# A change to a kernel

A Trainium2 kernel in Tile. Each change is traced through the code before it is run; then its result is given, and at the end why.

## The inputs

From the reference program:

~~~python
D_MODEL = 1024
BATCH = 1
SEQ = 512
DEPTH = 1
MOBA_HEADS = 8
MOBA_HEAD_DIM = 64
MOBA_WIDTH = MOBA_HEADS * MOBA_HEAD_DIM
MOBA_BLOCK = 256
MOBA_TOPK = 3
MOBA_QCHUNK = 128
HGRN_HEADS = 4
HGRN_KDIM = 128
HGRN_VDIM = 128
HGRN_WIDTH = HGRN_HEADS * HGRN_VDIM
HGRN_CHUNK = 64
LOG_DECAY_MASK = -1e4
EXP_CLIP = 30.0
REL_BUCKETS = 32
REL_MAX_DIST = 2048
PLE_DIM = 256
RMS_EPS = 1e-6
NEG_INF = -1e30
IN_COLS = (MOBA_WIDTH,) * 4 + (HGRN_HEADS * HGRN_KDIM,) * 2 + (HGRN_WIDTH,) * 2 + (D_MODEL,) * 2
IN_WIDTH = sum(IN_COLS)
kernel_name = 'hybrid_moba_hgrn2_gated_merge'
_drawn_inputs = setup_inputs
def setup_inputs(seed: int = 0) -> dict:
    key = jax.random.key(seed)
    ks = jax.random.split(key, 14)
    f32 = jnp.float32
    nrm = lambda k, shp: jax.random.normal(k, shp, f32)
    return {
        'x': nrm(ks[0], (BATCH, SEQ, D_MODEL)),
        'p': nrm(ks[1], (DEPTH, BATCH, SEQ, PLE_DIM)),
        'norm_gain': 1.0 + 0.05 * nrm(ks[2], (DEPTH, D_MODEL)),
        'w_in': nrm(ks[3], (DEPTH, D_MODEL, IN_WIDTH)) * D_MODEL ** -0.5,
        'q_norm_gain': 1.0 + 0.05 * nrm(ks[4], (DEPTH, MOBA_HEAD_DIM)),
        'k_norm_gain': 1.0 + 0.05 * nrm(ks[5], (DEPTH, MOBA_HEAD_DIM)),
        'rel_bias': 0.5 * nrm(ks[6], (REL_BUCKETS, MOBA_HEADS)),
        'hgrn_lb_logits': 0.1 * nrm(ks[7], (DEPTH, HGRN_HEADS * HGRN_KDIM)),
        'hgrn_out_gain': 1.0 + 0.05 * nrm(ks[8], (DEPTH, HGRN_WIDTH)),
        'w_up_a': nrm(ks[9], (DEPTH, MOBA_WIDTH, D_MODEL)) * MOBA_WIDTH ** -0.5,
        'w_up_b': nrm(ks[10], (DEPTH, HGRN_WIDTH, D_MODEL)) * HGRN_WIDTH ** -0.5,
        'w_out': nrm(ks[11], (DEPTH, D_MODEL, D_MODEL)) * D_MODEL ** -0.5,
        'w_ple': nrm(ks[12], (DEPTH, PLE_DIM, D_MODEL)) * PLE_DIM ** -0.5,
        'w_ple_gate': nrm(ks[13], (DEPTH, D_MODEL, D_MODEL)) * D_MODEL ** -0.5,
    }
def setup_inputs(seed=0):
    import zlib
    import numpy as np
    out = dict(_drawn_inputs(seed))
    spreads = {}
    factors = {'q_norm_gain': 8.0, 'k_norm_gain': 8.0, 'rel_bias': 3.077, 'hgrn_out_gain': 4.29}
    for name, (base, spread) in spreads.items():
        noise = np.random.default_rng([zlib.crc32(name.encode()), seed]).standard_normal(out[name].shape)
        drawn = base * np.exp(spread * noise) if base else spread * noise
        out[name] = jnp.asarray(drawn.astype(out[name].dtype))
    for name, factor in factors.items():
        out[name] = (out[name] * factor).astype(out[name].dtype)
    return out
~~~

## The kernel

This version passes the check below. Parts that the changes do not touch are left out, as marked.

~~~python
import math
from contextlib import ExitStack
import numpy as np
import concourse.bass as bass
import concourse.tile as tile
from concourse import mybir
from concourse._compat import with_exitstack
from concourse.masks import make_identity
F32 = mybir.dt.float32
R = mybir.dt.float32r
I32 = mybir.dt.int32
AF = mybir.ActivationFunctionType
OP = mybir.AluOpType
AX = mybir.AxisListType
S = 512
D = 1024
KD = D // 128
NT = S // 128
HEADS = 8
HPAIRS = 4
GH = 4
PLE = 256
# ... lines 23 to 41 stand in the diff
FIRST = {mybir.EngineType.Activation, mybir.EngineType.DVE, mybir.EngineType.SP}
NSMALL = 18
@with_exitstack
def hybrid_layer_kernel(
    ctx: ExitStack,
    tc: tile.TileContext,
    xT: bass.AP,
    xhead: bass.AP,
    pT: bass.AP,
    smalls: bass.AP,
    ed: bass.AP,
    masks: bass.AP,
    w_tok: bass.AP,
    w_tr: bass.AP,
    w_up: bass.AP,
    w_o: bass.AP,
    w_g: bass.AP,
    w_p: bass.AP,
    out: bass.AP,
):
    nc = tc.nc
    V, A, G, PE = nc.vector, nc.scalar, nc.gpsimd, nc.tensor
    cst = ctx.enter_context(tc.tile_pool(name="cst", bufs=1))
    sb = ctx.enter_context(tc.tile_pool(name="sb", bufs=1))
# ... lines 66 to 72 stand in the diff
        return psum.tile([128, 512], F32, tag=tag, bufs={"mm": 3, "g": 2, "a": 3}[tag], name=name)
    now = [0.0]
    sides = []
    done = set()
    def spawn(gen, after=0.0):
        sides.append([now[0] + after, gen])
    def run_due():
        again = True
        while again:
            again = False
            for s_ in list(sides):
                w = s_[0]
# ... lines 85 to 87 left out
                elif w > now[0]:
                    continue
                again = True
                try:
                    y = next(s_[1])
                    s_[0] = y if callable(y) else now[0] + y
                except StopIteration:
                    sides.remove(s_)
    def tick(us):
        now[0] += us
        run_due()
    def cost(us):
        now[0] += us
# ... lines 101 to 110 stand in the diff
                held(inst)
            yield 0.0
        spawn(later(), us)
    def drain(name):
        while name not in done:
            tick(0.5)
    sm = cst.tile([128, NSMALL], F32, name="sm")
    mkf = cst.tile([128, 32 + 32 * len(LEVELS)], F32, name="mkf")
    xr = []
    def load_x(k0, k1):
        for k in range(k0, k1):
            t = unit("H", f"xr{k}")
            nc.sync.dma_start(t, xT[k])
            xr.append(t)
    pb = cst.tile([128, 10, 512], F32, name="pb")
    xfirst = pb[:, 0, 0:272]
    raw0 = unit("w", "wf0", shape=(128, 2, 512))
    A.preload_act_table_set("natural_log_exp_and_others")
    with tc.high_priority():
        nc.scalar.dma_start(sm, smalls)
    warm = bank("g", "warm")
    one = nc.const_aps.tensor(1.0, (128, 128), F32)
    for i in range(WARM):
        PE.matmul(warm[:, 0:128], one, one, start=True, stop=True)
# ... lines 135 to 138 left out
    ident = cst.tile([128, 128], F32, name="ident")
    make_identity(nc, ident)
    sc = cst.tile([128, NT, 128], F32, name="sc")
    G.memset(sc, 0.0)
    gain = sm[:, 0:8]
    kgain = sm[:, 9:10]
    ogain = sm[:, 10:14]
    lbl = sm[:, 14:18]
    eye = mkf[:, 0:32]
    mk = mkf[:, 32:].bitcast(I32).rearrange("p (l t) -> p l t", l=len(LEVELS))
    qgain = cst.tile([128, 1], F32, name="qgain")
    lb = cst.tile([128, 6, GH], F32, name="lb")
    lbv, ln1mlb = lb[:, 3], lb[:, 5]
    def lower_bound():
        V.tensor_scalar(qgain, sm[:, 8:9], 0.125, None, op0=OP.mult)
        V.tensor_copy(lb[:, 0], lbl)
        V.tensor_sub(lb[:, 1], lbl, lb[:, 0])
        A.activation(lb[:, 1], lb[:, 1], AF.Exp)
        V.reciprocal(lb[:, 2], lb[:, 1])
        V.tensor_mul(lb[:, 2], lb[:, 1], lb[:, 2])
        V.tensor_sub(lb[:, 3], lb[:, 2], lb[:, 2])
        V.tensor_scalar(lb[:, 4], lb[:, 3], -1.0, 1.0, op0=OP.mult, op1=OP.add)
        A.activation(lb[:, 5], lb[:, 4], AF.Ln)
    def split(hi, lo, src):
        A.activation(hi, src, AF.Copy)
        V.tensor_tensor(lo, src, hi.bitcast(F32), op=OP.subtract)
# ... lines 165 to 171 stand in the diff
        wseq.extend([(w_tr[0], KD, 128), (w_tr[4], KD, 128)])
        wseq.extend((w_tok[g, kp], 2, 512) for g in (0, 1) for kp in range(4))
        for kind, i in ORDER:
            if kind == "bf":
                wseq.extend([(w_tr[i], KD, 128), (w_tr[4 + i], KD, 128)])
            elif kind == "ub":
                wseq.append((w_up[i, 1], 4, 128))
            else:
                wseq.append((w_tr[{"bg": 12, "ag": 8, "ga": 16, "gb": 24}[kind] + i], KD, 128))
        for n in range(KD):
            wseq.append((w_up[n, 0], 4, 128))
        late.append(len(wseq))
        for n in range(KD):
            wseq.append((w_o[n], KD, 128))
        for n in range(KD):
            wseq.append((w_g[n], KD, 128))
    w_sequence()
    def w_load(upto):
        while len(wraw) <= min(upto, len(wseq) - 1):
            ap, kn, cols = wseq[len(wraw)]
            if len(wraw) >= late[0] or len(wraw) in EARLY:
                raw = unit("VV", f"wf{len(wraw)}", shape=(128, 2, 512)).rearrange("p a b -> p (a b)").rearrange(
                    "p (k c) -> p k c", k=kn)
            else:
                raw = unit("w", f"wf{len(wraw)}", shape=(128, kn, cols))
            (G if len(wraw) >= FAR else nc.sync).dma_start(raw, ap)
            wraw.append(raw)
    def w_split(upto):
        while len(wtile) <= min(upto, len(wseq) - 1):
            i = len(wtile)
            w_load(i)
# ... lines 203 to 209 stand in the diff
        wpos[0] += 1
        assert wseq[i][0] is ap or str(wseq[i][0]) == str(ap), i
        w_load(i + ahead + (LATE if i + ahead + LATE >= late[0] else 0))
        w_split(i + ahead)
        return wtile[i]
    def mm3(ps, wh, wl, xh, xl, kn, us=0.227):
        n, tot = 0, 3 * kn
        for k in range(kn):
            for a, b in ((wh, xh), (wh, xl), (wl, xh)):
                dense.append(PE.matmul(ps, a[:, k, :], b[k], start=(n == 0), stop=(n == tot - 1)))
                n += 1
            tick(3 * us)
    def sigmoid(dst, src):
        A.activation(dst, src, AF.Exp, scale=-1.0)
        A.activation(dst, dst, AF.Ln, bias=onec[:, 0:1])
        A.activation(dst, dst, AF.Exp, scale=-1.0)
    def rsqrt(y, t, ms):
        A.activation(t, ms, AF.Ln, bias=epsc[:ms.shape[0], 0:1])
        A.activation(y, t, AF.Exp, scale=-0.5)
        V.scalar_tensor_tensor(t, ms, EPS, y, op0=OP.add, op1=OP.mult)
        V.tensor_tensor(t, t, y, op=OP.mult)
        V.tensor_scalar(t, t, -0.5, 1.5, op0=OP.mult, op1=OP.add)
        V.tensor_tensor(y, y, t, op=OP.mult)
    def token_sums(sq, tmp, scale):
        V.transpose(tmp, sq)
        part = sb.tile([128, 16], F32, tag="n16", bufs=2, name="npart")
        V.tensor_reduce(part, tmp.rearrange("p (j c) -> p j c", c=32), axis=AX.X, op=OP.add)
        quad = sb.tile([32, 16, 4], F32, tag="n64", bufs=2, name="nquad")
        for i in range(4):
            A.activation(quad[:, :, i], part[32 * i:32 * i + 32], AF.Copy, scale=scale)
        ms = sb.tile([32, 16], F32, tag="n16", bufs=2, name="nms")
        V.tensor_reduce(ms, quad, axis=AX.X, op=OP.add)
        return ms
    def token_factor(ms):
        y = sb.tile([32, 16], F32, tag="n16b", bufs=2, name="ny")
        t = sb.tile([32, 16], F32, tag="n16b", bufs=2, name="nt")
        rsqrt(y, t, ms)
        return y
    def token_spread(dst, y):
        wide = sb.tile([128, 16], F32, tag="n16", bufs=2, name="nwide")
        for i in range(4):
            A.activation(wide[32 * i:32 * i + 32], y, AF.Copy)
        V.transpose(dst, wide[:, :, None].to_broadcast([128, 16, 32]))
    wraw.append(raw0)
    with tc.high_priority():
        nc.sync.dma_start(xfirst, xhead)
        for i in range(2):
            nc.sync.dma_start(raw0[:, 0, 256 * i:256 * i + 256], wseq[0][0][:, 0, 256 * i:256 * i + 256])
        x0 = unit("H", "xr0")
# ... lines 259 to 261 left out
        wraw.append(raw1)
        nc.sync.dma_start(raw1[:, 0], wseq[1][0][:, 0])
# ... lines 264 to 269 left out
    def x_gain(k0, k1):
        for k in range(k0, k1):
            h_ = unit("A", f"gh{k}", R)
            l_ = unit("A", f"gl{k}", R)
# ... lines 274 to 276 left out
    def w_halves(i):
        hi = unit("wh", f"wh{i}", R, (128, 2, 512))
        lo = unit("wl", f"wl{i}", R, (128, 2, 512))
# ... lines 280 to 301 left out
        V.tensor_tensor(ssum, ssum, t, op=OP.add)
    def x_normalise(rstd):
# ... lines 304 to 309 left out
        for k in range(KD):
            h_ = unit("X", f"xh{k}", R)
            l_ = unit("X", f"xl{k}", R)
# ... lines 313 to 318 left out
    def proj_tr(i, name):
        ws = weight(w_tr[i])
        ps = bank("mm", name)
        mm3(ps, ws[0], ws[1], xh, xl, KD)
        return ps
    def prod_tok(banks, xh, xl, w, k, kk, t):
        wh, wl = w
        s_ = slice(t * 128, t * 128 + 128)
        for i, (a, b) in enumerate(((xh[k], wh), (xl[k], wh), (xh[k], wl))):
            dense.append(PE.matmul(banks[t], a[:, s_], b[:, kk, :], start=(k == 0 and i == 0), stop=(k == KD - 1 and i == 2)))
        tick(0.681)
    def tok_pair(banks, xh, xl, ws, kp, one_by_one=False):
        w2 = [weight(w) for w in ws]
        if one_by_one:
            order = [(k2, kk, t) for k2 in range(2) for t in range(NT) for kk in range(2)]
        else:
            order = [(k2, kk, t) for h2 in (0, 2) for t in (h2, h2 + 1) for k2 in range(2) for kk in range(2)]
        for k2, kk, t in order:
            prod_tok(banks, xh, xl, w2[k2], 2 * (kp + k2) + kk, kk, t)
    def proj_tok(g, name, xh, xl):
        banks = [bank("mm" if t else "a", f"{name}{t}") for t in range(NT)]
        for kp in (0, 2):
            tok_pair(banks, xh, xl, [w_tok[g, kp], w_tok[g, kp + 1]], kp, kp == 0 and name == "ak")
        return banks
    def proj_values(xh, xl):
        bi = [bank("mm" if t < 3 else "a", f"bi{t}") for t in range(NT)]
        av = [bank("a" if t < 2 else "g", f"av{t}") for t in range(NT)]
        start(0)
        wb, wa = weight(w_tok[2, 0], 0), weight(w_tok[3, 0], 0)
        wh, wl = wb
        c0, c1 = slice(0, 256), slice(256, 512)
        for a, b, c in ((xh, wh, c0), (xl, wh, c0), (xh, wh, c1), (xl, wh, c1), (xh, wl, c0), (xh, wl, c1)):
            for t in range(2):
                PE.matmul(bi[t][:, c], a[0][:, t * 128:t * 128 + 128], b[:, 0, c],
                          start=(a is xh and b is wh and c == c0), stop=False)
# ... lines 354 to 356 left out
        for banks, w, k in ((av, wa, 0), (bi, wb, 1), (av, wa, 1)):
            for t in range(NT):
                prod_tok(banks, xh, xl, w, k, k, t)
        for kp in range(1, 4):
            start(kp)
            w = weight(w_tok[2, kp], 0)
            for kk, t in [(kk, t) for t in range(NT) for kk in range(2)] if kp == 3 else \
                    [(kk, t) for kk in range(2) for t in range(NT)]:
                prod_tok(bi, xh, xl, w, 2 * kp + kk, kk, t)
        return bi, av
    def proj_av(av, xh, xl):
        w = weight(w_tok[3, 1])
        for kk in range(2):
            for t in range(NT):
                prod_tok(av, xh, xl, w, 2 + kk, kk, t)
        tok_pair(av, xh, xl, [w_tok[3, 2], w_tok[3, 3]], 2)
    def values(banks, name, scale=None):
        v = []
        for t in range(NT):
            if t % 2 == 0:
                pair = unit("VV", f"{name}v{t}", shape=(128, 2, 512))
            v.append(pair[:, t % 2])
            A.activation(v[t], banks[t], AF.Copy, scale=1.0 if scale is None else scale[:, t:t + 1])
        return v
# ... lines 381 to 396 stand in the diff
        A.activation(a, a, AF.Exp, scale=-1.0)
        A.activation(a, a, AF.Ln, bias=onec[:, 0:1])
        um = unit("H", f"hu{h}")
        in_order(V.tensor_scalar(um, F, -1.0, 30.0, op0=OP.mult, op1=OP.min))
        A.activation(um, um, AF.Exp)
        A.activation(um, um, AF.Ln, bias=onec[:, 0:1], scale=lbv[:, h:h + 1])
        V.scalar_tensor_tensor(a, F, 0.0, a, op0=OP.min, op1=OP.subtract)
        kb = unit("H", f"hk{h}")
        V.tensor_tensor(kb, a, F, op=OP.subtract)
        A.activation(kb, kb, AF.Exp, bias=ln1mlb[:, h:h + 1])
        V.tensor_tensor(a, a, um, op=OP.add)
        cum = um
        for c in range(NT):
            s_ = slice(c * 128, c * 128 + 128)
            V.tensor_tensor_scan(cum[:, s_], onec.to_broadcast([128, 128]), a[:, s_], 0.0, OP.mult, OP.add)
        q = a
# ... lines 413 to 419 stand in the diff
            n = S // (2 * b)
            def v(t, half):
                return t.rearrange("p (n two b) -> p n two b", two=2, b=b)[:, :, half, :]
            ref = v(cum, 0)[:, :, b - 1:b].to_broadcast([128, n, b])
            if b > 1:
                in_order(V.tensor_tensor(v(x, 0), ref, v(cum, 0), op=OP.subtract))
                V.tensor_tensor(v(x, 1), v(cum, 1), ref, op=OP.subtract)
                A.activation(x, x, AF.Exp)
                V.tensor_tensor(v(x, 0), v(kb, 0), v(x, 0), op=OP.mult)
            else:
                in_order(V.tensor_tensor(v(x, 1), v(cum, 1), v(cum, 0), op=OP.subtract))
                A.activation(v(x, 1), v(x, 1), AF.Exp)
# ... lines 432 to 437 stand in the diff
            for c in range(NT):
                for g in range(4):
                    o = c * 128 + 32 * g
                    d, m = dst[32 * g:32 * g + 32, c, :], r[:, o:o + 32]
                    if b:
                        d, m = queries(d, b), queries(m, b)
                    PE.matmul(d, l[:, o:o + 32], m, start=True, stop=True)
            cost(0.25 if b else 0.4)
        s32 = unit("s32", f"s32{h}", shape=(128, NT, 32))
        def pred(li, src):
# ... lines 448 to 478 stand in the diff
            i = 64 * par
            A.activation(scv[0:64, :, par, 64:128], big[i:i + 64, 0:2, :], AF.Copy)
            for half in range(2):
# ... lines 482 to 567 stand in the diff
        ls = [unit("A", f"{name}l{i}", R) for i in range(HPAIRS)]
        raws = []
        ss = cst.tile([128, NT, HEADS], F32, name=name + "ss")
        y = cst.tile([128, NT, HEADS], F32, name=name + "y")
# ... lines 572 to 582 stand in the diff
            r3 = raws[t].rearrange("p (h d) -> p h d", h=HEADS)
            V.tensor_tensor(r3, r3, y[:, t, :, None].to_broadcast([128, HEADS, 64]), op=OP.mult)
        if others:
            parts.clear()
            others.pop()()
            held_from(7.0, list(parts))
        z0, d0 = (4, 0) if name == "q" else (0, 6)
        there = scratch.tile([128, NT, 512], F32, tag="there", name=f"{name}there")
        for t in range(NT):
            V.transpose(pb[:, z0 + t].rearrange("p (b i c) -> p b i c", b=4, c=32),
                        raws[t].rearrange("p (i b c) -> p b i c", b=4, c=32))
            nc.sync.dma_start(there[:, t], pb[:, z0 + t])
        turned = pb[:, d0:d0 + 4].rearrange("p s f -> p (s f)")
        def split_pairs(i0):
            for i in range(i0, HPAIRS):
                tp = turned.rearrange("p (u i c) -> p i u c", i=HPAIRS, c=32)[:, i]
                h_, l_ = (u[i].rearrange("p (u c) -> p u c", c=32) for u in (hs, ls))
                parts.append(held(A.activation(h_, tp, AF.Copy, scale=g)))
                V.scalar_tensor_tensor(l_, tp, g, h_.bitcast(F32), op0=OP.mult, op1=OP.subtract)
                res.append((hs[i], ls[i]))
        if name == "k":
            yield 15.0
            tp = bank("a", "ktp")
            for t in range(NT):
                PE.transpose(tp[:, t * 128:t * 128 + 128], raws[t][:, 0:128], ident)
            cost(0.44)
            with tc.high_priority(offset=AHEAD):
                scale_split(hs[0], ls[0], tp, g)
            res.append((hs[0], ls[0]))
        for b in range(4):
            nc.sync.dma_start(turned[32 * b:32 * b + 32].rearrange("k (t g f) -> k t g f", g=4, t=NT),
                              there.rearrange("(g k) t (b f) -> b k t g f", g=4, b=4)[b])
        others.append(lambda: split_pairs(0 if name == "q" else 1))
        yield 2.0
# ... lines 617 to 685 stand in the diff
            l_ = unit("A", f"yal{hp}", R)
            split(h_, l_, sag)
            res.append((h_, l_))
# ... lines 689 to 726 stand in the diff
            l_ = unit("A", "gl0", R)
            gh.append(h_)
            gl.append(l_)
            w0, w1 = w_halves(0), w_halves(1)
            next(w0)
            scale_split(h_[:, 0:256], l_[:, 0:256], xfirst[:, 0:256], xfirst[:, 256:257])
            next(w0)
            scale_split(h_[:, 256:512], l_[:, 256:512], xr[0][:, 256:512], gain[:, 0:1])
            t = unit("H", "xr3")
# ... lines 736 to 746 left out
            load_x(6, KD)
# ... lines 748 to 768 left out
        else:
            ms = token_sums(ssum, unit("H", "xtr"), 1.0 / D)
            w_split(5)
            y = token_factor(ms)
            for i in range(4):
                A.activation(rt[32 * i:32 * i + 32], y.rearrange("p (c i) -> p c i", i=4)[:, :, i], AF.Copy)
# ... lines 775 to 778 left out
    ya, yb, qn, kn, sags, sbgs = [], [], [], [], [], []
    with tc.manual_schedule(engines=FIRST):
        bi, av = proj_values(gh, gl)
    vb = values(bi, "bi", rt)
    with tc.manual_schedule(engines={mybir.EngineType.DVE}):
        norm = x_normalise(rstd)
        spawn(norm, next(norm))
        proj_av(av, gh, gl)
# ... lines 787 to 793 stand in the diff
        hgrn_gates(i, f_, q_)
    head(0)
    spawn(qk_norm("q", proj_tok(0, "aq", xh, xl), qgain[:, 0:1], qn))
    spawn(qk_norm("k", proj_tok(1, "ak", xh, xl), kgain, kn))
    spawn(attention(qn, kn, va, sags, ya))
    def up(i, n, ys, name):
        ws = weight(w_up[n, i])
        ps = bank("mm", name)
        mm3(ps, ws[0], ws[1], [y[0] for y in ys], [y[1] for y in ys], 4)
        return ps
    sg = {}
    for kind, i in ORDER:
        if kind == "bf":
            head(i)
        elif kind == "bg":
            sbgs.append(silu_block(12 + i, f"bg{i}"))
        elif kind == "ag":
            sags.append(silu_block(8 + i, f"ag{i}"))
        elif kind == "ub":
            drain(f"yb{GH - 1}")
            ps = up(1, i, yb, f"ub{i}")
            V.tensor_tensor(sg["gb", i], ps, sg["gb", i], op=OP.mult)
        else:
            ps = proj_tr({"ga": 16, "gb": 24}[kind] + i, f"{kind}{i}")
            sg[kind, i] = unit("A" if kind == "ga" and i < 4 else "H", f"s{kind}{i}")
            sigmoid(sg[kind, i], ps)
    mh, ml = [], []
    for n in range(KD):
        ga, gb = sg["ga", n], sg["gb", n]
        drain(f"ya{HPAIRS - 1}")
        ps = up(0, n, ya, f"ua{n}")
        h_ = unit("YB", f"mh{n}", R)
        l_ = unit("A", f"ml{n}", R)
        with tc.high_priority(offset=AHEAD):
            V.tensor_tensor(ga, ps, ga, op=OP.mult)
            V.tensor_tensor(ga, ga, gb, op=OP.add)
            split(h_, l_, ga)
        mh.append(h_)
        ml.append(l_)
    hh, hl, hf = [], [], []
    for n in range(KD):
        ws = weight(w_o[n])
        xres = unit("T", f"xres{n}")
        nc.sync.dma_start(xres, xT[n])
        ps = bank("mm", f"h{n}")
        mm3(ps, ws[0], ws[1], mh, ml, KD)
        t = unit("H", f"hf{n}")
        V.tensor_tensor(t, ps, xres, op=OP.add)
        h_ = unit("X", f"hh{n}", R)
        l_ = unit("X", f"hl{n}", R)
        split(h_, l_, t)
        hh.append(h_)
        hl.append(l_)
        hf.append(t)
    ph, pl = [], []
    for k in range(2):
# ... lines 850 to 853 left out
        h_ = unit("A", f"ph{k}", R)
        l_ = unit("A", f"pl{k}", R)
# ... lines 856 to 858 left out
    for n in range(KD):
# ... lines 860 to 867 left out
        parts = 1 if n < KD - 1 else 2
        w = 512 // parts
        for i in range(parts):
            s_ = slice(i * w, i * w + w)
            def ple():
                mm3(pe[:, s_], pwh[:, n % 2], pwl[:, n % 2], [a[:, s_] for a in ph], [a[:, s_] for a in pl], 2)
# ... lines 874 to 876 left out
            ps = bank("mm", f"g{n}_{i}")
            mm3(ps[:, :w], ws[0], ws[1], [a[:, s_] for a in hh], [a[:, s_] for a in hl], KD)
            if last:
                ple()
            t = unit("Q", f"sg{n}_{i}")
            A.activation(t[:, :w], ps[:, :w], AF.Sigmoid)
            V.tensor_tensor(t[:, :w], t[:, :w], pe[:, s_], op=OP.mult)
            V.tensor_tensor(t[:, :w], t[:, :w], hf[n][:, s_], op=OP.add)
            nc.sync.dma_start(out[n][:, s_], t[:, :w])
# ... lines 886 to 892 left out
def kernel(**inputs):
    import numpy as _np
    import concourse.bacc as _bacc
    import concourse.tile as _tile
    from concourse import mybir as _mybir
    from concourse.bass_utils import run_bass_kernel_spmd as _run
# ... lines 899 to 902 left out
    tr = _blocks(_np.concatenate([col(5), col(4), col(3), col(7), w_in[:, 4096:]], axis=1), KD)
    up = _np.stack([_blocks(g["w_up_a"][0], 4), _blocks(g["w_up_b"][0], 4)], axis=1)
    wple = _blocks(g["w_ple"][0], 2).reshape(4, 2, 128, 2, 128).transpose(0, 2, 1, 3, 4)
    fm = lambda v: v.reshape(-1, 128).T
# ... lines 907 to 911 left out
    ed = _np.full((HEADS, 640), NEG, _np.float32)
    ed[:, 127:639] = g["rel_bias"].T[:, [_bucket(r) for r in range(512)]]
    i32 = _np.arange(32)
    mk = _np.zeros((128, len(LEVELS), 32), _np.float32)
    for li, b in enumerate(LEVELS):
# ... lines 917 to 919 left out
    eye = _np.tile(_np.eye(32, dtype=_np.float32), (4, 1))
    ins = [
        ("xT", g["x"][0].T.reshape(KD, 128, S)),
        ("xhead", _np.concatenate([g["x"][0, :256, :128].T, _np.repeat(g["norm_gain"][0, :128, None], 16, axis=1)], axis=1)),
        ("pT", g["p"][0, 0].T.reshape(2, 128, S).transpose(1, 0, 2)),
        ("smalls", smalls), ("ed", ed),
        ("masks", _np.concatenate([eye, mk.reshape(128, -1)], axis=1)),
# ... lines 927 to 933 stand in the diff
        arrays[f"in_{name}_dram"] = a
        args.append(nc.dram_tensor(f"in_{name}_dram", a.shape, _mybir.dt.from_np(a.dtype), kind="ExternalInput").ap())
    args.append(nc.dram_tensor("out_0_dram", (KD, 128, S), F32, kind="ExternalOutput").ap())
    with _tile.TileContext(nc, schedule_with_timeline_sim=True) as tc:
        hybrid_layer_kernel(tc, *args)
    r = _run(nc, [arrays], core_ids=[0])
    got = _np.asarray(r.results[0]["out_0_dram"]).reshape(1, D, S)
    return _np.ascontiguousarray(got.transpose(0, 2, 1))
~~~

## The check

Each version is built for the chip and then run in the instruction-level simulator with its race detector on. The run must end, and the outputs must be finite and agree with the reference within bounds. A version can fail by a data race, a semaphore race, a deadlock, NaN or inf, wrong values, a read of memory that it has not written, or a refusal by the build. The simulator fills memory that was never written with NaN and refuses most reads of bytes that still belong to an earlier tile. Tile gives a tile its slot at its first write; tiles of one tag take their slots in the order in which the code first writes them, while other ready work may be reordered; a deadlock over slots is found when the kernel is built.

## Change 1, to the kernel above

~~~diff
--- before.py
+++ after.py
@@ -23,19 +23,22 @@
 EPS = 1e-6
 NEG = -1e30
 LEVELS = (16, 8, 4, 2, 1)
-STEPS = ((0, 1, 2), (3,))
-PACE = (20.0, 21.0)
-HP = 2.5
+PACE = 39.0
+AHEAD_T = 8.0
+HP = 2.8
 H0 = 8.0
-BESIDE = 30.0
+H1 = 10.0
+HOP = 10.0
+O3 = 14.0
 LD = 2
 LATE = 3
 EARLY = (2, 3, 4, 5)
 WARM = 9
+WAIT = 16
 XN = (0.6,) * 7 + (2.0, 0.6)
-ORDER = [("bg", 0), ("ag", 0), ("bf", 1), ("bg", 1), ("ag", 1), ("gb", 0), ("bf", 2), ("gb", 1), ("gb", 2), ("bg", 2), ("ag", 2),
-         ("gb", 3), ("bf", 3), ("gb", 4), ("gb", 5), ("bg", 3), ("ag", 3), ("ga", 0), ("ga", 1), ("gb", 6), ("gb", 7),
-         ("ga", 4), ("ga", 2), ("ga", 3), ("ga", 5), ("ga", 6), ("ga", 7)] + [("ub", i) for i in range(KD)]
+ORDER = [("bg", 0), ("ag", 0), ("bf", 1), ("bg", 1), ("ag", 1), ("gb", 0), ("gb", 1), ("gb", 2),
+         ("bf", 2), ("bg", 2), ("ag", 2), ("gb", 3), ("gb", 4), ("gb", 5),
+         ("bf", 3), ("bg", 3), ("ag", 3), ("gb", 6), ("gb", 7)] + [("ga", i) for i in range(KD)] + [("ub", i) for i in range(KD)]
 AHEAD = 150
 FAR = 10
 ENG = {mybir.EngineType.PE}
@@ -66,7 +69,7 @@
     psum = ctx.enter_context(tc.tile_pool(name="psum", bufs=1, space=bass.MemoryType.PSUM))
     ctx.enter_context(tc.manual_schedule(engines=ENG))
     scratch = ctx.enter_context(tc.tile_pool(name="scratch", bufs=2, space=bass.MemoryType.DRAM))
-    BUFS = {"w": 2, "wh": 3, "wl": 3, "A": 16, "X": 16, "YB": 8, "H": 12, "T": 3, "Q": 4, "KT": 2, "SG": 4, "VV": 4, "s32": 1, "st": 1, "N": 1, "ps": 8}
+    BUFS = {"w": 2, "wh": 3, "wl": 3, "A": 16, "X": 16, "YB": 8, "H": 14, "T": 3, "Q": 7, "KT": 2, "SG": 4, "VV": 4, "s32": 1, "st": 1, "N": 1, "ps": 8}
     def unit(tag, name, dt=F32, shape=(128, 512)):
         return sb.tile(list(shape), dt, tag=tag, bufs=BUFS[tag], name=name)
     def bank(tag, name):
@@ -101,10 +104,12 @@
     def in_order(inst):
         tc.stamp_issue_order_token(inst.ins, "side")
     dense = []
-    def held(inst):
-        tc.add_manual_dep(inst.ins, dense[-1].ins.name,
+    def behind(inst, other):
+        tc.add_manual_dep(inst.ins, other.ins.name,
                           mybir.DependencyInfo(mybir.DependencyClass.NoSync, mybir.DependencyReason.SCHED_ONLY))
         return inst
+    def held(inst):
+        return behind(inst, dense[-1])
     def held_from(us, insts, until=None):
         def later():
             for inst in insts if until not in done else []:
@@ -165,7 +170,7 @@
     def scale_split(hi, lo, src, g):
         A.activation(hi, src, AF.Copy, scale=g)
         V.scalar_tensor_tensor(lo, src, g, hi.bitcast(F32), op0=OP.mult, op1=OP.subtract)
-    wseq, wraw, wtile, wpos = [], [], [], [0]
+    wseq, wraw, wtile, wpos, rounds = [], [], [], [0], {}
     late = []
     def w_sequence():
         wseq.extend((w_tok[g, kp], 2, 512) for g, kp in ((2, 0), (3, 0), (2, 1), (2, 2), (2, 3), (3, 1), (3, 2), (3, 3)))
@@ -203,7 +208,8 @@
             ap, kn, cols = wseq[i]
             hi = unit("wh", f"wh{i}", R, (128, kn, cols))
             lo = unit("wl", f"wl{i}", R, (128, kn, cols))
-            split(hi, lo, wraw[i])
+            rounds[i] = A.activation(hi, wraw[i], AF.Copy)
+            V.tensor_tensor(lo, wraw[i], hi.bitcast(F32), op=OP.subtract)
             wtile.append((hi, lo))
     def weight(ap, ahead=LD):
         i = wpos[0]
@@ -381,16 +387,12 @@
     def silu_block(i, name):
         ps = proj_tr(i, name)
         t = unit("SG", name + "s")
-        sigmoid(t, ps)
-        V.tensor_tensor(t, t, ps, op=OP.mult)
+        with tc.high_priority(offset=AHEAD):
+            sigmoid(t, ps)
+            V.tensor_tensor(t, t, ps, op=OP.mult)
         done.add(name)
         return t
     hg = {}
-    runs = [1000]
-    def beside_attention():
-        seen, until = runs[0], now[0] + BESIDE
-        if seen < 1000:
-            yield lambda: runs[0] > seen or now[0] >= until
     def hgrn_gates(h, F, Q):
         a = unit("H", f"ha{h}")
         A.activation(a, F, AF.Abs)
@@ -413,7 +415,7 @@
         sigmoid(q, Q)
         V.tensor_tensor(q, q, Q, op=OP.mult)
         hg[h] = (kb, q, cum)
-    def hgrn_intra(h):
+    def hgrn_levels(h):
         kb, q, cum = hg[h]
         def kq(b):
             x = unit("Q", f"hx{h}_{b}")
@@ -432,6 +434,33 @@
                 A.activation(v(x, 0), v(kb, 0), AF.Copy)
             V.tensor_tensor(v(x, 1), v(q, 1), v(x, 1), op=OP.mult)
             return x
+        nk = 3 * 128
+        kd = unit("KT", f"hkd{h}")
+        cv = cum.rearrange("p (c t) -> p c t", c=NT)
+        k3 = kd[:, :nk].rearrange("p (c t) -> p c t", c=3)
+        V.tensor_tensor(k3, cv[:, 0:3, 127:128].to_broadcast([128, 3, 128]), cv[:, 0:3, :], op=OP.subtract)
+        A.activation(kd[:, :nk], kd[:, :nk], AF.Exp)
+        V.tensor_tensor(kd[:, :nk], kd[:, :nk], kb[:, :nk], op=OP.mult)
+        kts = unit("KT", f"hkt{h}")
+        V.transpose(kts[:, :nk].rearrange("p (b c k) -> p b c k", b=4, c=3),
+                    kd[:, :nk].rearrange("p (c b k) -> p b c k", c=3, b=4))
+        there = scratch.tile([128, 4, 96], F32, tag="turn", name=f"hkt{h}there")
+        nc.sync.dma_start(there.rearrange("p b f -> p (b f)"), kts[:, :nk])
+        for b in range(4):
+            nc.sync.dma_start(kts[32 * b:32 * b + 32, :nk].rearrange("p (g f) -> p g f", g=4),
+                              there.rearrange("(g s) b f -> b s g f", g=4)[b])
+        yield HP
+        ks = {}
+        for b in (64, 32, 1) + LEVELS[:-1]:
+            ks[b] = kq(b)
+            yield HP
+        A.activation(cum, cum, AF.Exp)
+        held(A.activation(kd[:, :nk].rearrange("p (c g k) -> p g c k", c=3, g=4),
+                          kts[:, :nk].rearrange("p (g c k) -> p g c k", g=4, c=3), AF.Copy))
+        hg[h] += (kd, ks)
+        done.add(f"levels{h}")
+    def hgrn_intra(h):
+        kb, q, cum, kd, ks = hg[h]
         def queries(t, b):
             return t.rearrange("p (n two b) -> p n two b", two=2, b=b)[:, :, 1, :]
         def diag(dst, l, r, b=None):
@@ -448,31 +477,23 @@
             def half(t):
                 return t.rearrange("p c (n two b) -> p c n two b", two=2, b=LEVELS[li])[:, :, :, 1, :]
             V.copy_predicated(half(s32), half(mk[:, li, None, :].to_broadcast([128, NT, 32])), half(src))
-        k64 = kq(64)
-        yield HP
-        k32 = kq(32)
-        yield HP
-        k1 = kq(1)
-        yield HP
-        k16 = kq(16)
-        yield HP
-        yield from beside_attention()
-        lpb = bank("g", f"lpb{h}").rearrange("p (l c t) -> p l c t", l=4, c=NT)
+        lpb = bank("mm" if h == 0 else "g", f"lpb{h}").rearrange("p (l c t) -> p l c t", l=4, c=NT)
         big = lpb[:, 2:4].rearrange("p l c t -> p (l c t)").rearrange("p (c t) -> p c t", c=NT)
         lpa = bank("g", f"lpa{h}").rearrange("p (l c t) -> p l c t", l=4, c=NT)
         for c in range(NT):
             for half in range(2):
                 o, i = c * 128 + 32 * half, 64 * (c % 2) + 32 * half
-                PE.matmul(big[i:i + 32, c // 2, :], k64[:, o:o + 32], k64[:, c * 128 + 64:c * 128 + 128],
+                PE.matmul(big[i:i + 32, c // 2, :], ks[64][:, o:o + 32], ks[64][:, c * 128 + 64:c * 128 + 128],
                           start=True, stop=True)
         for c in range(NT):
             for half in range(2):
                 o, i = c * 128 + 64 * half, 64 * (c % 2) + 32 * half
-                PE.matmul(big[i:i + 32, 2 + c // 2, 0:32], k32[:, o:o + 32], k32[:, o + 32:o + 64], start=True, stop=True)
+                PE.matmul(big[i:i + 32, 2 + c // 2, 0:32], ks[32][:, o:o + 32], ks[32][:, o + 32:o + 64], start=True, stop=True)
         cost(0.3)
         diag(lpb[:, 1], kb, q)
-        diag(lpb[:, 0], k1, k1, 1)
-        diag(lpa[:, 0], k16, k16, 16)
+        diag(lpb[:, 0], ks[1], ks[1], 1)
+        for i in range(4):
+            diag(lpa[:, i], ks[LEVELS[i]], ks[LEVELS[i]], LEVELS[i])
         V.tensor_tensor(s32, lpb[:, 1], eye[:, None, :].to_broadcast([128, NT, 32]), op=OP.mult)
         scv = sc.rearrange("p (i two) t -> p i two t", two=2)
         for par in range(2):
@@ -482,86 +503,61 @@
                 j = 64 * half
                 A.activation(scv[j:j + 32, :, par, j + 32:j + 64], big[i + 32 * half:i + 32 * half + 32, 2:4, 0:32], AF.Copy)
         pred(4, lpb[:, 0])
-        yield HP
-        ks = []
-        for b in (8, 4, 2):
-            ks.append(kq(b))
-            yield HP
-        kd = unit("KT", f"hkd{h}")
-        cv = cum.rearrange("p (c t) -> p c t", c=NT)
-        nk = 3 * 128
-        k3 = kd[:, :nk].rearrange("p (c t) -> p c t", c=3)
-        in_order(V.tensor_tensor(k3, cv[:, 0:3, 127:128].to_broadcast([128, 3, 128]), cv[:, 0:3, :], op=OP.subtract))
-        A.activation(kd[:, :nk], kd[:, :nk], AF.Exp)
-        V.tensor_tensor(kd[:, :nk], kd[:, :nk], kb[:, :nk], op=OP.mult)
-        A.activation(cum, cum, AF.Exp)
-        V.tensor_tensor(q[:, 128:], q[:, 128:], cum[:, 128:], op=OP.mult)
-        yield from beside_attention()
-        for i, k_ in enumerate(ks):
-            diag(lpa[:, 1 + i], k_, k_, LEVELS[1 + i])
         for i in range(4):
             pred(i, lpa[:, i])
         for g in range(4):
             s_ = slice(32 * g, 32 * g + 32)
             A.activation(sc[s_, :, s_], s32[s_], AF.Copy)
-        hg[h] += (kd,)
-    def hgrn_out(h, vb):
-        kb, q, cum, kd = hg[h][:4]
-        nk = 3 * 128
-        yield 1.0
-        kt = bank("g", f"hktp{h}")
+        V.tensor_tensor(q[:, 128:], q[:, 128:], cum[:, 128:], op=OP.mult)
+        done.add(f"run{h}")
+    def hgrn_states(h):
+        kd = hg[h][3]
+        dsp = bank("mm", f"hds{h}")
         for c in range(3):
-            PE.transpose(kt[:, c * 128:c * 128 + 128], kd[:, c * 128:c * 128 + 128], ident)
-        cost(0.33)
-        kts = unit("KT", f"hkt{h}")
-        A.activation(kts[:, :nk], kt[:, :nk], AF.Copy)
-        yield 4.0
-        hv = slice(h * 128, h * 128 + 128)
-        dsp = bank("g", f"hds{h}")
-        for c in range(3):
-            PE.matmul(dsp[:, c * 128:c * 128 + 128], kts[:, c * 128:c * 128 + 128], vb[c][:, hv],
+            PE.matmul(dsp[:, c * 128:c * 128 + 128], kd[:, c * 128:c * 128 + 128], vb[c][:, h * 128:h * 128 + 128],
                       start=True, stop=True)
         cost(0.65)
+        return dsp
+    sts = {}
+    def hgrn_decay(h, dsp):
+        cum = hg[h][2]
         st = unit("st", f"st{h}", shape=(128, 3, 128))
-        V.tensor_copy(st[:, 0], dsp[:, 0:128])
-        for c in (1, 2):
-            e = c * 128 + 127
-            V.scalar_tensor_tensor(st[:, c], st[:, c - 1], cum[:, e:e + 1], dsp[:, c * 128:c * 128 + 128],
-                                   op0=OP.mult, op1=OP.add)
-        yield 3.0
-        op_ = bank("g", f"hop{h}")
+        with tc.high_priority(offset=AHEAD):
+            V.tensor_copy(st[:, 0], dsp[:, 0:128])
+            for c in (1, 2):
+                e = c * 128 + 127
+                V.scalar_tensor_tensor(st[:, c], st[:, c - 1], cum[:, e:e + 1], dsp[:, c * 128:c * 128 + 128],
+                                       op0=OP.mult, op1=OP.add)
+        sts[h] = st
+    def hgrn_out(h):
+        q, st = hg[h][1], sts[h]
+        op_ = bank("mm", f"hop{h}")
         for c in range(NT):
             s_ = slice(c * 128, c * 128 + 128)
-            PE.matmul(op_[:, s_], vb[c][:, hv], sc[:, c, :], start=True, stop=(c == 0))
+            PE.matmul(op_[:, s_], vb[c][:, h * 128:h * 128 + 128], sc[:, c, :], start=True, stop=(c == 0))
             if c:
                 PE.matmul(op_[:, s_], st[:, c - 1], q[:, s_], start=False, stop=True)
         cost(1.5)
+        return op_
+    def hgrn_rest(h, op_):
         o = unit("YB", f"ho{h}")
         y = unit("N", f"hy{h}")
-        A.activation(o, op_, AF.Square)
+        sb_ = sbgs[h]
+        with tc.high_priority(offset=AHEAD):
+            A.activation(o, op_, AF.Square)
+            V.scalar_tensor_tensor(sb_, op_, ogain[:, h:h + 1], sb_, op0=OP.mult, op1=OP.mult)
         token_spread(y, token_factor(token_sums(o, y, 1.0 / 128)))
-        V.scalar_tensor_tensor(o, op_, ogain[:, h:h + 1], y, op0=OP.mult, op1=OP.mult)
-        hg[h] += (o,)
-    def hgrn_gated(h, sbg, res):
-        yield lambda: f"bg{h}" in done and (h == 0 or f"yb{h - 1}" in done)
-        sb_, o = sbg[h], hg[h][4]
-        V.tensor_tensor(sb_, sb_, o, op=OP.mult)
+        V.tensor_tensor(sb_, sb_, y, op=OP.mult)
         h_ = unit("YB", f"ybh{h}", R)
         l_ = unit("YB", f"ybl{h}", R)
         split(h_, l_, sb_)
-        res.append((h_, l_))
+        yb.append((h_, l_))
         done.add(f"yb{h}")
-    def hgrn_rest(h, vb, sbg, res):
-        yield from hgrn_out(h, vb)
-        yield from hgrn_gated(h, sbg, res)
-    def recurrence(vb, sbg, res):
+    def recurrence():
         for h in range(GH):
-            yield lambda: h in hg
-            if h == 0:
-                yield H0
-            yield from hgrn_intra(h)
-            spawn(hgrn_rest(h, vb, sbg, res))
-            yield HP
+            yield lambda: h in hg and (h == 0 or f"run{h - 1}" in done)
+            yield H0 if h == 0 else H1
+            yield from hgrn_levels(h)
     others, parts = [], []
     def qk_norm(name, banks, g, res):
         hs = [unit("A", f"{name}h{i}", R) for i in range(HPAIRS)]
@@ -572,11 +568,14 @@
         t_ = cst.tile([128, NT, HEADS], F32, name=name + "t")
         for t in range(NT):
             raw = pb[:, (0 if name == "q" else 4) + t]
-            A.activation(raw, banks[t], AF.Copy)
+            with tc.high_priority(offset=AHEAD):
+                copied = A.activation(raw, banks[t], AF.Copy)
             sq = pb[:, 8 + t % 2]
             A.activation(sq, raw, AF.Square)
             V.tensor_reduce(ss[:, t], sq.rearrange("p (h d) -> p h d", h=HEADS), axis=AX.X, op=OP.add)
             raws.append(raw)
+        if name == "q":
+            behind(rounds[WAIT], copied)
         V.tensor_scalar(ss, ss, 1.0 / 64, None, op0=OP.mult)
         rsqrt(y, t_, ss)
         for t in range(NT):
@@ -617,69 +616,63 @@
         done.add(name)
     def attention(qn, kn, va, sags, res):
         def place(qb, j):
-            return {0: (j, 0), 1: (2, 256 * j), 2: (j, 128), 3: (j, 0)}[qb]
-        def tiles(step):
-            return 2 + (len(STEPS[step]) > 1)
-        Z0, PT0 = (3, 2), (6, 4)
-        def scores(hp, step):
+            return {0: (j, 0), 1: (2, 256 * j), 2: (j, 128), 3: (3 + j, 0)}[qb]
+        pairs = (((3, 0), (3, 1)), ((1, 0), (0, 1)), ((0, 0), (1, 1)), ((2, 0), (2, 1)))
+        T, P, Z, S_, pts = {}, {}, {}, {}, {}
+        def bias(hp):
+            for j in range(2):
+                t = unit("T", f"bias{hp}{j}")
+                row = ed[2 * hp + j:2 * hp + j + 1, :]
+                held(nc.sync.dma_start(t, bass.AP(tensor=row.tensor, offset=row.offset, ap=[[1, 128], [1, 512]])))
+                T[hp, j] = t
+        def scores(hp):
             (qh, ql), (kh, kl) = qn[hp], kn[hp]
-            nt = tiles(step)
-            sps = [bank("a", f"s{hp}{step}{i}") for i in range(nt)]
-            extra = bank("mm", f"s{hp}{step}x") if nt > 2 else None
-            def where(qb, j):
-                b_, o = place(qb, j)
-                return (extra, 0) if (qb, j) == (1, 1) else (sps[b_], o)
-            for qb in STEPS[step]:
-                nk = 128 * (qb + 1)
+            S_[hp] = [bank("a" if i < 3 else "g", f"s{hp}{i}") for i in range(5)]
+            for pair in pairs:
                 for i in range(3):
-                    for j in range(2):
+                    for qb, j in pair:
+                        nk = 128 * (qb + 1)
                         js = slice(64 * j, 64 * j + 64)
-                        b_, o = where(qb, j)
-                        PE.matmul(b_[:, o:o + nk], (qh, ql, qh)[i][js, qb * 128:qb * 128 + 128], (kh, kh, kl)[i][js, :nk],
-                                  start=(i == 0), stop=(i == 2))
-            cost(sum(3 * max(0.107, (qb + 1) * 0.0538) for qb in STEPS[step]))
-            return where
-        def softmax(hp, step, T, where):
-            nt = tiles(step)
-            z = pb[:, Z0[step]:Z0[step] + nt].rearrange("p t f -> p (t f)").rearrange("p (b t f) -> p b t f", b=4, t=nt)
+                        b_, o = place(qb, j)
+                        PE.matmul(S_[hp][b_][:, o:o + nk], (qh, ql, qh)[i][js, qb * 128:qb * 128 + 128],
+                                  (kh, kh, kl)[i][js, :nk], start=(i == 0), stop=(i == 2))
+            cost(2.3)
+        def softmax(hp):
+            P[hp] = pb[:, 5 * (hp % 2):5 * (hp % 2) + 5]
             with tc.high_priority(offset=AHEAD):
-                left = [sum(place(qb, j)[0] == b for qb in STEPS[step] for j in range(2)) for b in range(nt)]
-                for qb, j in [(qb, j) for qb in STEPS[step] for j in range(2)]:
+                for qb, j in [u for pair in pairs for u in pair]:
                     b_, o = place(qb, j)
                     nk = 128 * (qb + 1)
-                    p_ = pb[:, b_, o:o + nk]
+                    p_ = P[hp][:, b_, o:o + nk]
                     st = unit("ps", f"ps{hp}{qb}{j}", shape=(128, 4))
-                    s_, so = where(qb, j)
-                    in_order(V.tensor_tensor_reduce(p_, s_[:, so:so + nk], T[j][:, nk - 1::-1], -1.0, 3e38,
+                    in_order(V.tensor_tensor_reduce(p_, S_[hp][b_][:, o:o + nk], T[hp, j][:, nk - 1::-1], -1.0, 3e38,
                                                     OP.add, OP.min, st[:, 0:1]))
                     A.activation(p_, p_, AF.Exp, bias=st[:, 0:1], scale=-1.0, accum_out=st[:, 1:2])
                     V.reciprocal(st[:, 2:3], st[:, 1:2])
                     A.activation(p_, p_, AF.Copy, scale=st[:, 2:3])
-                    left[b_] -= 1
-                    if left[b_] == 0:
-                        V.transpose(z[:, :, b_, :].rearrange("p b (n c) -> p b n c", c=32),
-                                    pb[:, b_].rearrange("p (n b c) -> p b n c", b=4, c=32))
-            return z
-        def sorted_groups(step, z):
-            nt = tiles(step)
-            pt = pb[:, PT0[step]:PT0[step] + nt].rearrange("p t f -> p (t f)").rearrange("p (a t f) -> p a t f", a=4, t=nt)
+        def turn(hp):
+            zb = 5 - 5 * (hp % 2)
+            z = pb[:, zb:zb + 5].rearrange("p t f -> p (t f)").rearrange("p (b t f) -> p b t f", b=4, t=5)
+            pt = P[hp].rearrange("p t f -> p (t f)").rearrange("p (a t f) -> p a t f", a=4, t=5)
             with tc.high_priority(offset=AHEAD):
+                for b_ in (3, 4, 2, 0, 1):
+                    V.transpose(z[:, :, b_, :].rearrange("p b (n c) -> p b n c", c=32),
+                                P[hp][:, b_].rearrange("p (n b c) -> p b n c", b=4, c=32))
                 for a in range(4):
                     for b in range(4):
                         nc.sync.dma_start(pt[32 * b:32 * b + 32, a], z[32 * a:32 * a + 32, b])
-            return pt.rearrange("p a t (n c) -> p a (t n) c", c=32)
-        def out_values(hp, pts):
+            pts[hp] = pt.rearrange("p a t (n c) -> p a (t n) c", c=32)
+        def out_values(hp):
             o = bank("mm", f"o{hp}")
-            for step, pt in enumerate(pts):
-                for qb in STEPS[step]:
-                    qs = slice(qb * 128, qb * 128 + 128)
-                    for kb in range(qb + 1):
-                        for j in range(2):
-                            h0 = hp * 128 + 64 * j
-                            b_, o0 = place(qb, j)
-                            PE.matmul(o[64 * j:64 * j + 64, qs], va[kb][:, h0:h0 + 64], pt[:, :, 4 * b_ + o0 // 128 + kb, :],
-                                      start=(kb == 0), stop=(kb == qb))
-            cost(1.5)
+            for qb in range(NT):
+                qs = slice(qb * 128, qb * 128 + 128)
+                for kb in range(qb + 1):
+                    for j in range(2):
+                        h0 = hp * 128 + 64 * j
+                        b_, o0 = place(qb, j)
+                        PE.matmul(o[64 * j:64 * j + 64, qs], va[kb][:, h0:h0 + 64], pts[hp][:, :, 4 * b_ + o0 // 128 + kb, :],
+                                  start=(kb == 0), stop=(kb == qb))
+            cost(2.3)
             sag = sags[hp]
             V.tensor_tensor(sag, o, sag, op=OP.mult)
             h_ = unit("A", f"yah{hp}", R)
@@ -689,38 +682,35 @@
             done.add(f"ya{hp}")
         while not {"q", "k"} <= done:
             yield lambda: {"q", "k"} <= done
+        bias(0)
         yield 5.0
-        runs[0] = 0
-        NS = len(STEPS)
-        steps = [(hp, i) for hp in range(HPAIRS) for i in range(NS)]
-        T, pts = {}, {}
-        for n in range(len(steps) + 1):
-            if n >= 1:
-                yield PACE[steps[n - 1][1]]
-            if n < len(steps):
-                hp, i = steps[n]
-                if i == 0:
-                    for j in range(2):
-                        t = unit("T", f"bias{hp}{j}")
-                        row = ed[2 * hp + j:2 * hp + j + 1, :]
-                        held(nc.sync.dma_start(t, bass.AP(tensor=row.tensor, offset=row.offset,
-                                                          ap=[[1, 128], [1, 512]])))
-                        T[hp, j] = t
-                where = scores(hp, i)
-            if n >= 1 and steps[n - 1][1] == NS - 1:
-                ho = steps[n - 1][0]
-                while f"ag{ho}" not in done:
-                    yield lambda: f"ag{ho}" in done
-                out_values(ho, [pts.pop(n - NS + i_) for i_ in range(NS)])
-            if n < len(steps):
-                z = softmax(hp, i, [T[hp, 0], T[hp, 1]], where)
-                if others:
-                    parts.clear()
-                    others.pop()()
-                    held_from(14.0, list(parts))
-                pts[n] = sorted_groups(i, z)
-            runs[0] += 1
-        runs[0] += 1000
+        for hp in range(HPAIRS):
+            if hp:
+                yield PACE - AHEAD_T
+                bias(hp)
+                yield AHEAD_T
+            yield lambda: f"levels{hp}" in done
+            dsp = hgrn_states(hp)
+            if hp:
+                op_ = hgrn_out(hp - 1)
+            hgrn_decay(hp, dsp)
+            if hp:
+                hgrn_rest(hp - 1, op_)
+            scores(hp)
+            softmax(hp)
+            if hp:
+                out_values(hp - 1)
+            hgrn_intra(hp)
+            if others:
+                parts.clear()
+                others.pop()()
+                for n_, p_ in enumerate(list(parts)):
+                    held_from(16.0 + 2.0 * n_, [p_])
+            turn(hp)
+        yield HOP
+        hgrn_rest(GH - 1, hgrn_out(GH - 1))
+        yield O3
+        out_values(HPAIRS - 1)
     def start(kp):
         if kp == 0:
             h_ = unit("A", "gh0", R)
@@ -787,7 +777,7 @@
         drain("x")
     va = values(av, "av", rt)
     lower_bound()
-    spawn(recurrence(vb, sbgs, yb))
+    spawn(recurrence())
     def head(i):
         f_ = proj_tr(i, f"bf{i}")
         q_ = proj_tr(4 + i, f"bq{i}")
@@ -927,7 +917,7 @@
         ("w_tok", tok), ("w_tr", tr), ("w_up", up), ("w_o", _blocks(g["w_out"][0], KD)),
         ("w_g", _blocks(g["w_ple_gate"][0], KD)), ("w_p", wple),
     ]
-    nc = _bacc.Bacc("TRN2", target_bir_lowering=False, num_devices=1)
+    nc = _bacc.Bacc("TRN2", target_bir_lowering=False, num_devices=1, dynamic_dma_scratch_size=4096)
     arrays, args = {}, []
     for name, a in ins:
         a = _np.ascontiguousarray(a)
~~~

### Trace

1. Hunks, in order.
- Constants: new pacing, `WAIT = 16`, new `ORDER`.
- `BUFS`: H 12→14, Q 4→7.
- `behind`: a scheduling-only edge.
- `rounds`: records the ScalarE half of each weight split in `w_split`.
- `silu_block`: priority only; `beside_attention` removed.
- `hgrn_levels`: `kd` turned through DRAM tag `turn` and KT; seven `kq` tiles in Q.
- `hgrn_intra`, `hgrn_states`, `hgrn_decay`, `hgrn_out`, `hgrn_rest`: plain calls; `dsp`, `op_` and `lpb0` move to `mm`; `st` has one slot.
- `qk_norm`: `behind(rounds[WAIT], copied)`.
- `attention`: five score banks (3 `a`, 2 `g`), the `extra` bank removed, `pb` used as halves 0:5 and 5:10.
- Driver loop rewritten; the waits on `bg{h}` and `ag{h}` are gone.
- DMA scratch set to 4096 bytes.

2. Space. H and Q grow by 5 × 2048 = 10240 bytes per partition. The scratch falls from 16 KiB to 4096, freeing 12288. The net is 2048 bytes less.

3. Does `rounds[16]` exist? `wseq` has 8 + 2 entries, then `aq` at 10–13 and `ak` at 14–17. The q generator first runs on the first tick of `ak`, after `weight` of 14 and 15 split up to 17. The key exists. `copied` needs only the `aq` banks and `pb[:, 3]`, so the edge forms no cycle.

4. The turn of `kd`. With key 32g+k and token 128c+32b+s, `V.transpose` gives `kts[32g+s, (b c k)]`. The reload writes `kts[32b+s, (g c k)]` from `there[(g s), b]`. The final copy stores `kd[token, (c g k)]`, so `kd[:, c*128:c*128+128]` is token × key, as `dsp` needs. All 384 columns are written at each stage.

5. In-place updates. All seven `kq(b)` read `cum` before `A.activation(cum, cum, AF.Exp)`. `q[:, 128:]` is scaled after `diag(lpb[:, 1], kb, q)`. `hgrn_out(hp - 1)` reads `sc` before `hgrn_intra(hp)` rewrites it. `hgrn_rest` forms `op_`·gain·gate·`y`, the old product reordered, with one PSUM tensor input.

6. When does each trip fire? A tick is 0.681 and a projection is 8 ticks, counted from `bg0`. The k generator starts at tick 1, resumes at 24 (then `cost(0.44)`), and ends at 27. `yield 5.0` gives trip 0 at tick 35. Each later trip adds 46 + 12 ticks: 93, 151, 209. The projections run bg0, ag0, bf1, bq1, bg1, ag1, gb0–2, bf2, bq2, bg2, and so on. Tick 35 lies in bg1, 93 in bg2 (89–96), 151 in bg3 (145–152), 209 in ga4. `levels1` ends at 35 + 15 + 8 × 5 = 90, ahead of 93; later heads keep that margin.

7. Can `mm` (3 slots) lock? `st{hp}` needs `st{hp-1}` released by the `op_` matmuls, and `dsp` is held until `st{hp}` is written. So `dsp` and `op_` need a slot each. Inside `bq`, `f_` and `q_` hold two slots and the cycle would close. By step 6 no trip fires there: open projection + `dsp` + `op_` = 3. `o{hp-1}` then takes the slot of `dsp`.

8. The removed waits. `sbgs[hp-1]` and `sags[hp-1]` are appended by ticks 16, 48 and 104 for trips at 93, 151 and 209; head 3's come by tick 160. SG has 4 slots: bg2's sigmoid follows tick 96 and needs bg0 or ag0 freed at 93; bg3's follows 152 and needs bg1 or ag1 freed at 151. Tight, yet in order.

9. Other tags.
- Q: 7 levels in 7 slots, refilled only after `run{h-1}`.
- KT: `kd` and `kts`; `kd` is freed by `hgrn_states`.
- H at the gates of head 3: six `gb`, `q1`, three of head 2, three of head 3 = 13 of 14. At the end: 8 + 4 = 12.
- A: after trip 2, twelve q/k tiles are free; `ya0`, `ya1` take four and ga0–3 four.
- `g`: `lpb` and `lpa` follow the release of score banks 3 and 4 by `softmax`, which waits on nothing later.

10. `pb` halves. Trip 0: `softmax` writes 0:5. k's `split_pairs(1)` reads 6:10 before `turn(0)` writes `z` at 5:10. Trip 1: `softmax` writes 5:10, `out_values(0)` reads 0:5, then `turn(1)` overwrites 0:5. Trip 3 mirrors trip 1, and `out_values(3)` reads 5:10 last. Coverage: tiles 0 and 1 hold qb0 at 0:128 and qb2 at 128:512, tile 2 holds two 256-column parts, tiles 3 and 4 are full. Every byte the transposes read is written first.

11. Accumulation flags. Each pair writes two different banks: (3,4), (2,1), (0,2), (0,1). A group's three matmuls end before the next `start` in that bank, so no open sum loses its bits.

12. Row tiles in one bank? `js = slice(64 * j, 64 * j + 64)` slices both operands, so j=0 is the row tile at partition 0 and j=1 the one at 64. `place(1, j)` returns `(2, 256 * j)`: both heads write `S_[hp][2]`, on all 128 output partitions. The old code sent `(1, 1)` to `extra`; that line is deleted. The issue order round the seam is (1,0) i=2 → bank 2, (0,1) i=2 → bank 1, (0,0) i=0 → bank 0, (1,1) i=0 → bank 2.
The Trainium skill, page "PSUM — Partial Sum Buffer", states that different row tiles must not access one bank at the same time, that software must synchronise them, and that disjoint columns do not help. The Trainium skill, page "TensorE: Matmul & The Clock Gate", states that matmuls start and end in program order, but that those on different row groups run concurrently, a few nanoseconds apart. Ending in order does not put the end of (1,0) before the start of (1,1). Two 128-column matmuls lie between them; whether they amount to a fence, the Trainium skill does not say. The columns 0:256 and 256:512 are disjoint, but that is not what decides: two TensorE instructions get queue order only, and no printed line adds a wait. The pair stands unordered on every trip, first at tick 35.

13. Weighing. Space, slots, layouts, flags and values close on printed lines. The smaller scratch ring is a minor risk: the GpSimd loads are 128 partitions of short rows. One fault stays open, the two row tiles writing score bank 2 with only queue order between them, and it is present on every schedule. The spacing by two matmuls may be accepted as enough, in which case the version passes. The forecast is a PSUM bank conflict in `scores(0)`.

Verdict before the run: it fails with a data race (chance of passing: 42 in 100).

### Result

The version failed with a data race.

~~~text
PsumBankConflict: PSUM bank conflict (core 0): PE WRITE(s02_1227) and the earlier PE WRITE(s02_1227) both use PSUM bank 5, partitions 0-31, and nothing orders them: the earlier instruction is PE instruction #570 and engine PE is only synchronized with PE instructions through #523. PSUM collision: two Tensor Engine matmuls from different row tiles (stationary operands at SBUF partitions 0 and 64, tiling mode 64x128) write the same PSUM bank quadrant (partitions 0-127 and 0-127) without ordering. The PE array runs different row tiles of one tiling mode concurrently; on trn2 this is NRT error 1004 (PSUM_COLLISION) at 4 or more fp32 columns per matmul and silently wrong sums at 1-2 columns.
Prior Instruction I-1240 :  PE Matmult out=[dt.float32@s02_1227_set:[[512, 128], [1, 256]]] in=[dt.float32r@kl0_994_set:[[512, 64], [1, 256]], dt.float32r@qh0_808_set+128:[[512, 64], [1, 128]]] start_tensor_calc=False stop_tensor_calc=True tile_size=(64, 128) tile_position=(0, 0) 
Current Instruction I-1243 :  PE Matmult out=[dt.float32@s02_1227_set+256:[[512, 128], [1, 256]]] in=[dt.float32r@kh0_990_set+32768:[[512, 64], [1, 256]], dt.float32r@qh0_808_set+32896:[[512, 64], [1, 128]]] start_tensor_calc=True stop_tensor_calc=False tile_size=(64, 128) tile_position=(64, 0) 
~~~

## Trying a fix

Step 12 found this: `s02` is `S_[0][2]`, bank 5. I-1240 closes (1,0) from row tile 0; I-1243 opens (1,1) from row tile 64. The fault is `place(1, j)` serving as PSUM address. A repair must give (1,1) its own bank.

~~~diff
--- before.py
+++ after.py
@@ -618,4 +618,6 @@
         def place(qb, j):
             return {0: (j, 0), 1: (2, 256 * j), 2: (j, 128), 3: (3 + j, 0)}[qb]
+        def score_bank(hp, qb, j):
+            return S_[hp][5 if (qb, j) == (1, 1) else place(qb, j)[0]]
         pairs = (((3, 0), (3, 1)), ((1, 0), (0, 1)), ((0, 0), (1, 1)), ((2, 0), (2, 1)))
         T, P, Z, S_, pts = {}, {}, {}, {}, {}
@@ -628,5 +630,5 @@
         def scores(hp):
             (qh, ql), (kh, kl) = qn[hp], kn[hp]
-            S_[hp] = [bank("a" if i < 3 else "g", f"s{hp}{i}") for i in range(5)]
+            S_[hp] = [bank(("a", "a", "a", "g", "g", "mm")[i], f"s{hp}{i}") for i in range(6)]
             for pair in pairs:
                 for i in range(3):
@@ -635,5 +637,5 @@
                         js = slice(64 * j, 64 * j + 64)
                         b_, o = place(qb, j)
-                        PE.matmul(S_[hp][b_][:, o:o + nk], (qh, ql, qh)[i][js, qb * 128:qb * 128 + 128],
+                        PE.matmul(score_bank(hp, qb, j)[:, o:o + nk], (qh, ql, qh)[i][js, qb * 128:qb * 128 + 128],
                                   (kh, kh, kl)[i][js, :nk], start=(i == 0), stop=(i == 2))
             cost(2.3)
@@ -646,5 +648,5 @@
                     p_ = P[hp][:, b_, o:o + nk]
                     st = unit("ps", f"ps{hp}{qb}{j}", shape=(128, 4))
-                    in_order(V.tensor_tensor_reduce(p_, S_[hp][b_][:, o:o + nk], T[hp, j][:, nk - 1::-1], -1.0, 3e38,
+                    in_order(V.tensor_tensor_reduce(p_, score_bank(hp, qb, j)[:, o:o + nk], T[hp, j][:, nk - 1::-1], -1.0, 3e38,
                                                     OP.add, OP.min, st[:, 0:1]))
                     A.activation(p_, p_, AF.Exp, bias=st[:, 0:1], scale=-1.0, accum_out=st[:, 1:2])
~~~

Every score bank now has one row tile, and the layout in `pb` stays. The new risk is the three `mm` slots: open projection, `dsp` and `op_` may fill them. The sixth bank then takes the slot of `dsp`, which `hgrn_decay` frees after the earlier `op_` matmuls; `o` or `lpb0` follows once a reader frees a slot. No wait points forward. A fault hidden behind the first, in slots or the smaller scratch ring, remains possible. Chance of passing: 77 in 100.

The patched version passed the check.

The run confirms that no score bank is written from two row tiles without order; it was not run on a chip. The patch cures the fault. It gives up the change's removal of the sixth score bank: `scores` takes an `mm` slot and may wait for `dsp` or `op_`. "A repair must give (1,1) its own bank" is too strong: a wait between the row tiles would also do. "No wait points forward" leans on left-out lines of `run_due`.

## Why change 1 failed

The rule that decides is the one that step 12 takes from the page "PSUM — Partial Sum Buffer": different row tiles must not access one bank at the same time, and software must synchronise them. The passing kernel had the same entry for block 1 in `place`, but `where` sent `(1, 1)` to `extra`. That page reports error 1004 when such writes collide on trn2; whether these two overlap across the intervening matmuls is not run.

The trace in hindsight. Step 12 decided it and named the reported pair. The result settles the doubt of steps 12 and 13 for the check: two matmuls in between are no fence, so the chance given was too high. The trace named no second fault, and none showed. The patched version keeps the 4096-byte scratch, the `behind` edge, the removed waits and the `pb` halves, and adds one more `mm` tile; the simulator accepted them, which settles nothing about a chip. Step 6 rested on left-out lines of `run_due`, steps 7 to 9 on its ticks, and step 13's "short rows" was a guess. Step 13's claim that the slots close on printed lines was therefore too strong.

To carry over. When a change repacks matmul outputs into PSUM banks or removes a spare bank, list for each bank the start partitions of the operands of every matmul that writes it. Two row tiles of one tiling mode that write the same quadrant of one bank need separate banks, or a wait or an explicit drain between them; disjoint columns and a few matmuls in between did not satisfy the check.
